# A change to a kernel

A Trainium2 kernel in raw Bass. Each change is traced through the code before it is run; then its result is given, and at the end why.

## The inputs

From the reference program:

~~~python
D_MODEL = 1024
BATCH = 1
SEQ = 256
DEPTH = 1
GROUP_HEADS = 4
HEAD_DIM = 64
GROUP_WIDTH = GROUP_HEADS * HEAD_DIM
N_GROUPS = 4
D_MIX = N_GROUPS * GROUP_WIDTH
IN_SIZES = (GROUP_WIDTH, GROUP_WIDTH, GROUP_WIDTH, GROUP_WIDTH, GROUP_HEADS, GROUP_HEADS, GROUP_WIDTH, GROUP_WIDTH, GROUP_WIDTH, GROUP_WIDTH, GROUP_WIDTH, GROUP_WIDTH, GROUP_WIDTH, GROUP_WIDTH, GROUP_WIDTH, GROUP_WIDTH)
N_IN = sum(IN_SIZES)
MLSTM_F_OFFSET = 4 * GROUP_WIDTH + GROUP_HEADS
MLSTM_CHUNK = 64
HGRN_CHUNK = 64
SCONV_WIDTH = 3
MOBA_BLOCK = 256
MOBA_TOPK = 3
MOBA_QCHUNK = 32
REL_BUCKETS = 32
REL_MAX_DIST = 128
N_MEM = 256
CROSS_HEADS = 4
CROSS_HEAD_DIM = 128
CROSS_WIDTH = CROSS_HEADS * CROSS_HEAD_DIM
D_FF = 2816
FFN_CONV_WIDTH = 3
RMS_EPS = 1e-6
NEG_BIG = -1e30
FOX_HEADS = 8
NSA_HEADS = 8
NSA_GROUPS = 2
NSA_HPG = NSA_HEADS // NSA_GROUPS
BRANCH_WIDTH = 512
N_BRANCH = 2
N_NSA_BRANCH = 3
ROPE_DIM = HEAD_DIM // 4
ROPE_THETA = 500000.0
Q_BLOCK = 128
CMP_LEN = 32
def setup_inputs(seed=0):
    out = dict(first_inputs(seed))
    for name, value in second_inputs(seed + 1).items():
        if name != "x":
            out[name + "_2"] = value
    return out
def setup_inputs(seed=0):
    import zlib
    import numpy as np
    out = dict(_drawn_inputs(seed))
    spreads = {}
    factors = {'mlstm_norm': 3.443,
     'hgrn_norm': 3.324,
     'ffn_conv_b': 8.0,
     'norm_mix_2': 8.0,
     'fox_f_bias_2': 64.0,
     'nsa_cmp_pos_2': 8.0,
     'norm_ffn_2': 8.0,
     'peer_u_2': 2.932,
     'norm_final_2': 8.122}
    for name, (base, spread) in spreads.items():
        noise = np.random.default_rng([zlib.crc32(name.encode()), seed]).standard_normal(out[name].shape)
        drawn = base * np.exp(spread * noise) if base else spread * noise
        out[name] = jnp.asarray(drawn.astype(out[name].dtype))
    for name, factor in factors.items():
        out[name] = (out[name] * factor).astype(out[name].dtype)
    return out
~~~

## The kernel

This version passes the check below. Parts that the changes do not touch are left out, as marked.

~~~python
from contextlib import ExitStack
import numpy as np
import concourse.bass as bass
from concourse import mybir
P = 128
T = 256
NT = T // P
DM = 1024
KC = DM // P
PC = 1024
NR = 4
NB = 4
HD = 64
# ... lines 14 to 17 left out
NCMP = 15
# ... lines 19 to 28 left out
GW = 256
O_MQ, O_MK, O_MV, O_MO = 0, GW, 2 * GW, 3 * GW
O_GI, O_GF = 4 * GW, 4 * GW + 4
O_C = 4 * GW + 8
O_CB, O_CC, O_CH, O_AQ, O_AK, O_AV, O_HQ, O_HF, O_HI, O_HG = (O_C + k * GW for k in range(10))
T1 = [("hf", O_HF), ("hq", O_HQ), ("mq", O_MQ), ("mk", O_MK), ("aq", O_AQ), ("ak", O_AK),
# ... lines 35 to 50 left out
COLS = {}
# ... lines 52 to 94 left out
ATT1 = att_units("moba")
ATT2 = att_units("cross")
ATT3 = att_units("fox") + att_units("cmp") + att_units("slc") + att_units("win")
UNITS = ATT1 + ATT2 + ATT3
HALF_AT = [22 * k // 14 for k in range(14)]
def merge_halves(i):
    return [(1 + k // 2, k % 2) for k, step in enumerate(HALF_AT) if step == i]
def merge_feeds(i):
    return [1 + k // 2 for k, step in enumerate(HALF_AT) if k % 2 and max(step, HALF_AT[k - 1] + 1) == i]
LV = 8
MEM = [("ck", 0), ("ck", 1), ("cv", 0), ("cv", 1)]
IN1 = [("T1", i) for i in range(len(T1))] + [("R1", i) for i in range(len(R1))]
Y_ORDER = (0, 2, 1)
EVEN_ODD = {2: (0, 1), 4: (0, 2, 1, 3)}
def jobs():
# ... lines 110 to 131 left out
    def slot(k):
        job(IN1[k], "t1_copied" if IN1[k][0] == "T1" else "r1_copied")
# ... lines 134 to 139 left out
    job(("bias",), "relvec_copied")
# ... lines 141 to 204 left out
JOBS = jobs()
JOB = {name: n for n, (name, _, _) in enumerate(JOBS)}
def build(nc, a):
    with ExitStack() as ctx:
        sems = {}
        def S(name):
            if name not in sems:
                sems[name] = ctx.enter_context(nc.semaphore(name))
            return sems[name]
        BASE = -(-nc.sbuf_base // 32) * 32
        def sb(name, at, n, dt=F32):
# ... lines 216 to 220 left out
        at = 160 + wide
# ... lines 222 to 242 left out
            def take(self, n):
                at, self.at = self.at, self.at + -(-n // 8) * 8
                assert self.at <= AREA, (self.at, AREA)
                return area[:, at:at + n]
        def K(name, lo=0, n=None):
            at, w = CONST[name]
            if at < 256:
                return fixc[:, at + lo:at + (w if n is None else lo + n)]
            at -= 256
            return const[:, at + lo:at + (w if n is None else lo + n)]
        def C(name, lo=0, n=1):
            at, _ = COLS[name]
            return cols[:, at + lo:at + lo + n]
        ident = K("ident")
        pl = Place(0)
# ... lines 258 to 264 left out
        squared = att[:, 0:DM]
        stage = pl.at
        def split(name, pl, n):
            at = AREA_AT + pl.at
# ... lines 269 to 276 stand in the diff
        rows1 = pl.take(7 * GW)
        relb = pl.take(4 * 384)
        rel0 = relb[:, 0:512].rearrange("p (h s) -> p h s", h=4)
        rel1 = relb[:, 512:1536].rearrange("p (h s) -> p h s", h=4)
        ckT = pl.take(4 * T).rearrange("p (k t) -> p k t", k=4)
        cv = pl.take(NT * 512).rearrange("p (t n) -> p t n", t=NT)
        ya = pl.take(NT * GW).rearrange("p (t n) -> p t n", t=NT)
# ... lines 284 to 291 stand in the diff
        hk = pl.take(512)
        memr = area[:, pl.at - NT * DM:pl.at].rearrange("p (t d) -> p t d", t=NT)
        pad = pl.take(2 * 258).rearrange("p (k t) -> p k t", k=2)
        oc = hgD
        relv = gain[:, 0:512]
        sel4 = pl.take(512).rearrange("p (h t) -> p h t", h=4)
        cqT = t1[:, 0:4]
        pl = Place(stage)
        hidh, hidl = (z.rearrange("p (k t) -> p k t", k=FC) for z in split("hid", pl, FC * T))
        ht = pl.take(T)
        gpad = pl.take(2 * 258).rearrange("p (k t) -> p k t", k=2)
        fa = pl.take(2 * T).rearrange("p (k t) -> p k t", k=2)
        pl = Place(stage)
# ... lines 305 to 311 stand in the diff
        fv = pl.take(NT * 512).rearrange("p (t n) -> p t n", t=NT)
        vv = pl.take(NT * 256).rearrange("p (t n) -> p t n", t=NT)
        ng = pl.take(NT * 24).rearrange("p (t n) -> p t n", t=NT)
        rt = pl.take(2 * 512).rearrange("p (b n) -> p b n", b=2)
# ... lines 316 to 318 left out
        ckc = pl.take(96).rearrange("p (k n) -> p k n", k=3)
# ... lines 320 to 323 left out
        crow = ott[0:2 * NCMP].rearrange("p (j s n) -> p j s n", j=2, s=2)
        mg = pl.take(NT * 2 * DM).rearrange("p (t b n) -> p t b n", t=NT, b=2)
        pl = Place(stage)
# ... lines 327 to 338 left out
        pl = Place(0)
# ... lines 340 to 345 left out
        pl = Place(free)
        hot = pl.take(2 * 2 * 4 * NKEY).rearrange("p (b s q n) -> p b s q n", b=2, s=2, q=4)
        hm3 = hm.rearrange("p t (h d) -> p t h d", h=4)
# ... lines 349 to 366 left out
        def stepper(eng, chain):
            counts = {}
            def link(ins, name=chain):
                counts[name] = counts.get(name, 0) + 1
                ins.then_inc(S(name), 1)
                eng.wait_ge(S(name), counts[name])
            return link
# ... lines 374 to 376 left out
        def _(sp):
# ... lines 378 to 401 left out
        def _(pe):
            mm = nc.tensor.matmul
            def bank(name):
                n = JOB[name]
                if n >= NB:
                    _, sem, value = JOBS[n - NB]
# ... lines 408 to 412 left out
            def fence(ins):
                fences[0] += 1
                ins.then_inc(S("pe_fence"), 1)
                pe.wait_ge(S("pe_fence"), fences[0])
# ... lines 417 to 420 left out
            def mm3(out, w, x, first, last, q=0):
                ins = mm(out, w[0], x[0], start=first, stop=False)
                if q > 0:
                    ins.then_inc(S("piece_free"), 1)
                mm(out, w[0], x[1], start=False, stop=False)
                return mm(out, w[1], x[0], start=False, stop=last)
# ... lines 427 to 438 left out
            def proj_fresh(name, key, k):
                b = bank(name).rearrange("p (k t) -> p k t", k=2)
                q, r = piece(key, 0)
                for c in range(KC):
# ... lines 443 to 445 left out
                    ins = mm(b[:, 0, :], wh, XH[:, c, :], start=c == 0, stop=False)
                    if c == 0 and q > 0:
                        ins.then_inc(S("piece_free"), 1)
                    mm(b[:, 0, :], wl, XH[:, c, :], start=False, stop=False)
                for c in range(KC):
                    if c % 4 == 0:
                        pe.wait_ge(S("xT_ready"), 4 * k + 3 + c // 4)
                    wh, _ = part(r, lambda z: z[:, c * P:(c + 1) * P])
                    mm(b[:, 0, :], wh, XL[:, c, :], start=False, stop=c == KC - 1)
# ... lines 455 to 467 left out
            def proj_R(name, key):
                b = bank(name).rearrange("p (t n) -> p t n", t=2)
                (q0, r0), (q1, r1_) = piece(key, 0), piece(key, 1)
                for t in range(NT):
                    tok = slice(t * P, (t + 1) * P)
                    for c in range(KC):
                        k = c % 4
                        q = q0 if (t, c) == (0, 0) else q1 if (t, c) == (1, 4) else 0
                        ins = mm3(b[:, t, :], (XH[:, c, tok], XL[:, c, tok]),
# ... lines 477 to 479 left out
            def proj_acc(use, keys, src):
                last = 2 * len(keys) - 1
                def products(c, q, r, t, free):
                    for n in range(2):
                        tok = slice(t * P, (t + 1) * P)
                        ins = mm3(acc[:, t, n, :], (src[0][:, c, tok], src[1][:, c, tok]),
# ... lines 486 to 488 left out
                for i, key in enumerate(keys[:-1]):
# ... lines 490 to 500 left out
                for t in range(NT):
                    for k, (q, r) in enumerate(held):
                        ins = products(last - 1 + k, q, r, t, t == k)
                    ins.then_inc(S("acc_ready"), 1)
            def merge_half(j, t):
# ... lines 506 to 508 left out
                tok = slice(t * P, (t + 1) * P)
                (q0, r0), (q1, r1_) = piece(("merge", j), 0), piece(("merge", j), 1)
                for c in range(KC):
                    k = c % 4
                    q = q0 if (t, c) == (0, 0) else q1 if (t, c) == (1, 4) else 0
                    ins = mm3(b, (XH[:, c, tok], XL[:, c, tok]),
# ... lines 515 to 530 left out
            def score(u):
                kind, t, heads, n = UNITS[u]
                if kind == "cmp":
                    pe.wait_ge(S("roped_all"), 1)
                    pe.wait_ge(S("cmpk_ready"), 1)
                b = bank(("score", u))
# ... lines 537 to 560 stand in the diff
                b = bank(("turn", u))
                pe.wait_ge(S("att_exp"), u + 1)
                k = min(n, P)
                for i in range(len(heads) * n // k):
                    ins = nc.tensor.transpose(b[0:k, i * P:(i + 1) * P], attP[:, u % 2, i * k:(i + 1) * k], ident)
                done(ins, ("turn", u))
            def pv(u):
# ... lines 568 to 574 left out
                d = P if kind == "cross" else HD
                for i, h in enumerate(heads):
                    for j in range(nk):
                        if kind == "moba":
                            v = RR["av"][:, j, h * HD:(h + 1) * HD]
                        elif kind == "cross":
                            v = cv[:, j, h * P:(h + 1) * P]
                        elif kind == "fox":
                            v = fv[:, j, h * HD:(h + 1) * HD]
                        elif kind == "cmp":
                            v = cvr[0:NCMP, h // 4, :]
                        else:
                            at = (0 if kind == "slc" else P) + (h // 4) * HD
                            v = vv[:, j, at:at + HD]
                        ins = mm(b[:, i * d:(i + 1) * d], attT[0:k, u % 2, (i * nk + j) * P:(i * nk + j + 1) * P], v,
# ... lines 590 to 611 left out
            def input_slot(n):
                if n == 0:
                    proj_fresh(IN1[n], IN1[n], 0)
                else:
                    (proj_T if IN1[n][0] == "T1" else proj_R)(IN1[n], IN1[n])
            def level(lv):
                pe.wait_ge(S("hg_x"), lv + 1)
                for t in range(NT):
                    b = bank(("hG", lv, t))
                    for h in EVEN_ODD[4]:
                        if h == 1:
                            fence(ins)
                        r = slice((h % 2) * HD, (h % 2) * HD + HD)
                        at = (h // 2) * T + t * P
                        if lv == 0:
                            ks, qs = hk[r, at:at + P], TT["hq"][r, h // 2, t * P:(t + 1) * P]
                        else:
                            ks = qs = hgX[r, lv % 2, at:at + P]
                        ins = mm(b[:, h * P:(h + 1) * P], ks, qs, start=True, stop=True)
                    done(ins, ("hG", lv, t))
            ML = [(0, [0, 1], slice(0, T)), (0, [2, 3], slice(0, T)), (1, [0, 1, 2, 3], slice(P, T))]
            def mlstm_unit(u):
                s, heads, tok = ML[u]
# ... lines 635 to 649 stand in the diff
            pe.wait_ge(S("gw_split"), 1)
            gw1 = tuple(z[:, 0:64].rearrange("p (c n) -> p c n", c=KC) for z in (gwh, gwl))
            b = bank(("gate",)).rearrange("p (k t) -> p k t", k=2)
            for k in range(2):
# ... lines 654 to 657 left out
            done(mm(bank(("bias",))[0:4, :], C("rel", 0, 4)[0:33], K("oh")[0:33], start=True, stop=True), ("bias",))
# ... lines 659 to 667 left out
            for h in EVEN_ODD[4]:
                if h == 1:
                    fence(ins)
                r = slice((h % 2) * HD, (h % 2) * HD + HD)
                at = (h // 2) * T
                ins = mm(b[:, h * P:(h + 1) * P], hgX[r, LV % 2, at:at + P], hgX[r, LV % 2, at + P:at + T],
# ... lines 674 to 678 left out
            for q in range(2):
                for t in range(NT):
                    i = 2 * q + t
                    ins = nc.tensor.transpose(b[:, 4 * i:4 * i + 4], gi[0:4, 2 + q, t * P:(t + 1) * P], ident[0:4, 0:4])
            done(ins, ("mgT",))
            pe.wait_ge(S("sel_ready"), 1)
            pe.wait_ge(S("t1_copied"), len(T1))
# ... lines 686 to 693 left out
            for t in range(NT):
                b = bank(("mO", t))
                for h in range(4):
                    o = b[:, h * 65:(h + 1) * 65]
                    w0 = WT[:, h // 2, (h % 2) * T + t * P:(h % 2) * T + (t + 1) * P]
                    ins = mm(o, w0, v1[:, 0, h, :], start=True, stop=t == 0)
                    if t:
                        ins = mm(o, WT[:, 2, h * P:(h + 1) * P], v1[:, 1, h, :], start=False, stop=True)
                done(ins, ("mO", t))
            pe.wait_ge(S("hg_off"), 1)
            for t in range(NT):
                b = bank(("hO", t))
                for h in range(4):
                    o = b[:, h * HD:(h + 1) * HD]
                    ins = mm(o, hgA[:, t, h, :], RR["hi"][:, t, h * HD:(h + 1) * HD], start=True, stop=t == 0)
                    if t:
                        ins = mm(o, hgA[:, 2, h, :], RR["hi"][:, 0, h * HD:(h + 1) * HD], start=False, stop=True)
                done(ins, ("hO", t))
            attention(ATT1, 0)
            for i in Y_ORDER:
                src, sem, v = ((hm, "hn_done", 1), (ya, "att_out", len(ATT1)), (ho, "hn_done", 2))[i]
# ... lines 715 to 736 left out
            for i, key in enumerate(T2):
# ... lines 738 to 756 left out
            for i in range(3):
                b = bank(("rope", i)).rearrange("p (k t) -> p k t", k=2)
                for k in range(2):
                    ins = mm(b[:, k, :], K("rot"), t2[:, 2 * i + k, :], start=True, stop=True)
                done(ins, ("rope", i))
            pe.wait_ge(S("kw_split"), 1)
            b = bank(("crow",))[0:2 * NCMP].rearrange("p (j s n) -> p j s n", j=2, s=2)
            for j in range(2):
                for k in range(2):
                    q, r = piece(("cw1", j), k)
                    for i in range(8):
                        lp = 8 * k + i
                        rows = halves[:, :, r, i * P:(i + 1) * P]
                        ins = mm(b[:, j], kwh[:, j, lp, :], rows, start=lp == 0, stop=False)
                        if i == 0:
                            ins.then_inc(S("piece_free"), 1)
                        ins = mm(b[:, j], kwl[:, j, lp, :], rows, start=False, stop=lp == 15)
# ... lines 774 to 778 left out
            for j in range(2):
                for s in range(2):
                    ins = mm(b[:, 32 * j:32 * j + 30], crow[:, j, s], ident[0:30, 0:30], start=s == 0, stop=s == 1)
# ... lines 782 to 784 left out
            done(mm(bank(("ck2",))[:, 0:30], C("w2k", 0, 128), chid[:, 0, 0:30], start=True, stop=True), ("ck2",))
            def compressed_keys():
                pe.wait_ge(S("ck2_done"), 1)
                done(mm(bank(("crot",))[:, 0:30], K("rot"), ckc[:, 0, 0:30], start=True, stop=True), ("crot",))
                b = bank(("cv2",))
                for g in range(2):
                    ins = mm(b[0:NCMP, g * HD:(g + 1) * HD], chid[:, 1, g * NCMP:(g + 1) * NCMP], C("w2v", 0, 64),
# ... lines 792 to 819 left out
            for t in range(NT):
                for q in range(4):
                    b = bank(("ps", t, q))
                    for k in range(4):
                        ins = mm(b[:, k * P:(k + 1) * P], pqT[:, 4 * q + k, t * P:(t + 1) * P], keys[:, 4 * q + k, :],
# ... lines 825 to 858 left out
            for q in range(NB):
                _, sem, value = JOBS[n0 - NB + q]
# ... lines 861 to 863 left out
            for t in range(NT):
                with pe.Fori(AHEAD_TABLE // 8 * t, AHEAD_TABLE // 8 * (t + 1)) as i:
                    for j in range(8):
# ... lines 867 to 869 left out
                        for k in range(4):
                            ins = mm(ring[:, j % NB, k * NKEY:(k + 1) * NKEY], hot[:, j % 2, 0, k, :],
# ... lines 872 to 879 left out
            def hidden(q, r, b):
                pe.wait_ge(S("lo_ready"), q + 1)
                for c in range(KC):
                    w = part(r, lambda z: z[:, c * P:(c + 1) * P])
                    ins = mm(ring[:, b, 0:T], w[0], XH[:, c, :], start=c == 0, stop=False)
                    if c == 0:
                        ins.then_inc(S("piece_free"), 1)
                    mm(ring[:, b, 0:T], w[0], XL[:, c, :], start=False, stop=False)
                    ins = mm(ring[:, b, 0:T], w[1], XH[:, c, :], start=False, stop=c == KC - 1)
                ins.then_inc(S("ex_hidden"), 1)
            def spread(n, b, q, r, start=False, stop=False):
                pe.wait_ge(S("lo_ready"), q + 1)
                pe.wait_ge(S("ex_coef"), n + 3)
                for t in range(NT):
                    tok = slice(t * P, (t + 1) * P)
                    for n_ in range(2):
                        v = part(r, lambda z: z[:, n_ * 512:(n_ + 1) * 512])
                        o = acc[:, t, n_, :]
                        ins = mm(o, ch[:, b % 2, tok], v[0], start=start, stop=False, skip_group_check=not start)
                        if (t, n_) == (0, 0):
                            ins.then_inc(S("piece_free"), 1)
                        mm(o, ch[:, b % 2, tok], v[1], start=False, stop=False, skip_group_check=True)
                        ins = mm(o, cl[:, b % 2, tok], v[0], start=False, stop=stop)
# ... lines 903 to 922 left out
        def _(act):
            link = stepper(act, "act_step")
# ... lines 925 to 927 left out
            def root_of(src, t, out):
                at = ss[:, t:t + 1] if out is rms else ss[:, NT + t:NT + t + 1]
                link(A(squared, src, ACT.Square, accum_out=at))
                link(A(out[:, t:t + 1], at, ACT.Sqrt, scale=1.0 / DM, bias=eps), "rms")
# ... lines 932 to 950 left out
            def norm_T(k, g):
                for j in range(4):
                    t, h = j // 2, j % 2
                    b = got(act, ("xn", k, j))
                    for i in range(4):
                        c = 4 * h + i
                        ins = A(XH[:, c, t * P:(t + 1) * P], b[:, i * P:(i + 1) * P], ACT.Copy, scale=C(g, c))
# ... lines 958 to 969 left out
            def attention(units, u0):
                for i in range(len(units) + 1):
                    if i < len(units):
# ... lines 973 to 975 left out
                        for k in range(len(heads)):
                            ins = A(attP[:, u % 2, k * n:(k + 1) * n], attS[:, u % 2, k * n:(k + 1) * n], ACT.Exp,
                                    bias=amx[:, u % 4, k:k + 1], accum_out=asum[:, u % 4, k:k + 1])
                        link(ins, "att_exp")
                    if units is ATT3 and i == 0:
                        link(A(cvr[0:NCMP].rearrange("p g d -> p (g d)"), got(act, ("cv2",))[0:NCMP, 0:P], ACT.Copy),
# ... lines 982 to 1004 left out
            act.dma_start(rows1, bass.AP(a["rows1"].tensor, 0, [[0, P], [1, 7 * GW]])).then_inc(S("ld_rows1"), 16)
# ... lines 1006 to 1018 left out
            norm_T(0, "g_mix")
            act.wait_ge(S("ld_mem"), 16)
            for t in range(NT):
                root_of(memr[:, t, :], t, rms)
# ... lines 1023 to 1028 stand in the diff
            def level_exp(lv):
                act.wait_ge(S("hg_d"), lv)
                link(A(hgD[:, lv % 2, :], hgD[:, lv % 2, :], ACT.Exp), "hg_e")
            def mlstm_exp(u):
                act.wait_ge(S("ml_arg"), u + 1)
# ... lines 1034 to 1038 left out
            link(A(gi[0:4, 0, :], b[0:4, 0, :], ACT.Identity, bias=C("bi")[0:4]))
            link(A(gi[0:4, 1, :], b[0:4, 1, :], ACT.Identity, bias=C("bf")[0:4]), "gates_copied")
            link(A(gi[0:4, 2, :], gi[0:4, 1, :], ACT.Abs))
            link(A(gi[0:4, 2, :], gi[0:4, 2, :], ACT.Exp, scale=-1.0))
            link(A(gi[0:4, 2, :], gi[0:4, 2, :], ACT.Ln, bias=1.0), "ml_ln")
# ... lines 1044 to 1046 left out
            link(A(relv[0:4, :], got(act, ("bias",))[0:4, :], ACT.Copy), "relvec_copied")
# ... lines 1048 to 1054 left out
            link(A(gi[0:4, 3, :], gi[0:4, 7, :], ACT.Exp, scale=-1.0), "ml_em")
            level_exp(1)
            input_copy(3)
            for n in range(4, 11):
                feed(IN1[n])
                level_exp(n - 2)
                if n < len(T1):
# ... lines 1062 to 1118 left out
            for i in range(7):
                feed(T2[i])
                if i == 1:
                    b = got(act, ("gate2",))
                    link(A(cb[0:8, 0, :], b[0:8, 0:T], ACT.Identity, bias=C("foxb")[0:8]), "flog_copied")
# ... lines 1124 to 1126 left out
                    link(A(cb[0:8, 1, :], cb[0:8, 1, :], ACT.Ln, bias=1.0), "fox_ln")
                if i < 4:
                    b = got(act, ("T2", i)).rearrange("p (k t) -> p k t", k=2)
                    c = 2 * (i % 2)
                    A(foxh[0:HD, i // 2, c:c + 2, 0, :], b[0:HD], ACT.Copy)
                    link(A(foxh[HD:P, i // 2, c:c + 2, 1, :], b[HD:P], ACT.Copy), "t2_copied")
                else:
                    copy_job(("T2", i), t2[:, 2 * i - 8:2 * i - 6, :], "t2_copied")
                if i == 1:
                    link(A(ng, got(act, ("ngT",))[:, 0:64].rearrange("p (t n) -> p t n", t=NT)[:, :, 8:32], ACT.Copy), "ng_ready")
            for j, name in enumerate((("kc",), ("vc",))):
                feed(name)
                b = got(act, name).rearrange("p (k t) -> p k t", k=2)
                A(kc2[0:HD, j, :, :], b[0:HD], ACT.Copy)
                A(kc2[HD:P, j, :, T - 1:T], b[HD:P, :, T - 1:T], ACT.Copy)
                link(A(kc2[HD:P, j, :, 0:T - 1], b[HD:P, :, 1:T], ACT.Copy), "t2_copied")
# ... lines 1143 to 1149 left out
            link(A(crow.rearrange("p j s n -> p (j s n)"), got(act, ("crow",))[0:2 * NCMP], ACT.Copy), "crow_copied")
# ... lines 1151 to 1157 left out
            link(A(ckc[:, 0, 0:30], got(act, ("ck2",))[:, 0:30], ACT.Copy), "ck2_done")
# ... lines 1159 to 1255 left out
            act.wait_ge(S("x_wanted"), 1)
            load_gain(3, gain)
            root_ready()
            x_roots(5)
# ... lines 1260 to 1269 stand in the diff
            def decays(k):
                return cb[0:8, k, :].unsqueeze(1).to_broadcast([8, 4, T])
            G.tensor_copy(foxh[64:72, 1, :, 0, :], heads(0)).then_inc(S("fox_rows"), 1)
            G.tensor_copy(foxh[0:8, 1, :, 1, :], heads(1)).then_inc(S("fox_rows"), 1)
            G.tensor_copy(foxh[96:104, 0, :, 0, :], heads(0)).then_inc(S("fox_rows"), 1)
            G.tensor_copy(foxh[32:40, 0, :, 1, :], heads(1)).then_inc(S("fox_rows"), 1)
            pool.wait_ge(S("fox_decay"), 1)
            G.tensor_copy(foxh[64:72, 0, :, 0, :], decays(4)).then_inc(S("fox_rows"), 1)
            G.tensor_copy(foxh[0:8, 0, :, 1, :], decays(4)).then_inc(S("fox_rows"), 1)
            G.tensor_copy(foxh[96:104, 1, :, 0, :], decays(5)).then_inc(S("fox_rows"), 1)
            G.tensor_copy(foxh[32:40, 1, :, 1, :], decays(5)).then_inc(S("fox_rows"), 1)
        @block.vector
        def _(dve):
            link = stepper(dve, "dve_step")
# ... lines 1284 to 1294 left out
            def rest_norm(k, g):
                for j in range(4):
# ... lines 1297 to 1299 left out
                    for i in range(4):
                        c = 4 * h + i
                        at = slice(t * P, (t + 1) * P)
                        ins = stt(out=XL[:, c, at], in0=b[:, i * P:(i + 1) * P], scalar=C(g, c),
# ... lines 1304 to 1318 left out
            def post_norm(use):
                dve.wait_ge(S("ld_gain"), 16 * use)
                for t in range(NT):
# ... lines 1322 to 1324 left out
                    link(tt(x[:, t, :], x[:, t, :], tmp, ALU.add), "resid" if t else "resid_first")
            def attention(units, u0):
                for i in range(len(units) + 2):
                    if i < len(units):
# ... lines 1329 to 1335 left out
                        scale = P ** -0.5 if kind == "cross" else HD ** -0.5
                        if kind == "moba":
                            bias = (rel0 if t == 0 else rel1)[:, heads[0]:heads[0] + m, :]
                        elif kind == "cmp":
                            bias = K("maskC", t * NCMP, NCMP).unsqueeze(1).to_broadcast([P, m, n])
                        else:
                            bias = K("maskR", t * 256, n).unsqueeze(1).to_broadcast([P, m, n])
                        if kind == "cross":
                            link(ts(o, b, scale, None, ALU.mult), "att_scaled")
                        else:
                            link(stt(out=o, in0=b, scalar=scale, in1=bias, op0=ALU.mult, op1=ALU.add), "att_scaled")
# ... lines 1347 to 1354 stand in the diff
                        if i == 0:
                            head_norm(0, hm, rows1[:, 5 * GW:6 * GW], RR["mo"])
                        if i == 1:
                            head_norm(1, ho, rows1[:, 6 * GW:7 * GW], RR["hg"])
# ... lines 1359 to 1361 left out
                    if i >= 2:
# ... lines 1363 to 1365 left out
                        d = P if kind == "cross" else HD
                        dve.wait_ge(S("att_exp"), u + 1)
                        link(V.reciprocal(ars[:, 0:m], asum[:, u % 4, 0:m]))
                        if kind in ("cmp", "slc", "win"):
                            g = ng[:, t, :].rearrange("p (h k) -> p h k", k=3)[:, heads[0]:heads[0] + m,
                                                                              ("cmp", "slc", "win").index(kind)]
                            link(tt(ars[:, 0:m], ars[:, 0:m], g, ALU.mult))
                            if kind == "cmp":
                                link(ts(ars[:, 0:m], ars[:, 0:m], K("valid", t, 1), None, ALU.mult))
                        b = got(dve, ("pv", u))[:, 0:m * d].rearrange("p (h d) -> p h d", h=m)
                        r = ars[:, 0:m].unsqueeze(2).to_broadcast([P, m, d])
                        at = slice(heads[0] * d, (heads[0] + m) * d)
                        dst = {"moba": ya, "cross": oc, "fox": ofox}.get(kind, onsa)[:, t, at]
                        dst3 = dst.rearrange("p (h d) -> p h d", h=m)
                        if kind in ("slc", "win"):
                            o = ott[:, 0:m * d]
                            link(tt(o.rearrange("p (h d) -> p h d", h=m), b, r, ALU.mult))
                            link(tt(dst, dst, o, ALU.add), "att_out")
                        else:
                            link(tt(dst3, b, r, ALU.mult), "att_out")
            def head_sums(k, src):
# ... lines 1387 to 1389 left out
                link(V.tensor_reduce(hnm[k], sq, AX.X, ALU.add))
                link(ts(hnm[k], hnm[k], 1.0 / HD, EPS, ALU.mult, ALU.add), "hn_ms")
            def head_norm(k, src, g, gates):
# ... lines 1393 to 1395 left out
                link(tt(s8, s8, hnm[k].unsqueeze(2).to_broadcast([P, 8, HD]), ALU.mult))
                link(tt(src, src, g.unsqueeze(1).to_broadcast([P, NT, GW]), ALU.mult))
# ... lines 1398 to 1405 left out
            dve.wait_ge(S("gwh_ready"), 1)
            gw = cols[:, COLS["wg1"][0]:COLS["wg1"][0] + 320]
            link(tt(gwl, gw, gwh.bitcast(F32), ALU.subtract), "gw_split")
            normed(memr, rms)
# ... lines 1410 to 1415 stand in the diff
            feed(("T1", 0))
            feed(("T1", 1))
            dve.wait_ge(S("ml_ln"), 1)
            link(ts(row[3], row[1], 0.0, None, ALU.min))
            link(tt(row[3], row[3], row[2], ALU.subtract))
            link(V.memset(row[7], 1.0))
            link(V.tensor_tensor_scan(row[4], row[7], row[3], 0.0, ALU.mult, ALU.add))
            link(tt(row[2], row[0], row[4], ALU.subtract))
            link(V.memset(row[7], 0.0))
            feed(("T1", 2))
            link(V.tensor_tensor_scan(row[5], row[7], row[2], 0.0, ALU.max, ALU.max))
            link(ts(row[6], row[5], -1.0, None, ALU.mult))
            link(tt(row[7], row[4], row[5], ALU.add), "ml_rows")
# ... lines 1429 to 1432 left out
            link(ts(lbw[:, 0:2], lbw[:, 6:8], -1.0, 1.0, ALU.mult, ALU.add))
            dve.wait_ge(S("t1_copied"), 2)
            g = TT["hf"].rearrange("p c t -> p (c t)")
            hq = TT["hq"].rearrange("p c t -> p (c t)")
            for c in range(2):
                link(ts(TT["hf"][:, c, :], TT["hf"][:, c, :], lbw[:, c:c + 1], lbw[:, 6 + c:7 + c], ALU.mult, ALU.add))
            link(ts(hgX[:, 0, :], g, 1e-18, None, ALU.max), "hg_f")
            link(ts(hk, g, -1.0, 1.0, ALU.mult, ALU.add), "hg_x")
            def exponents(lv):
# ... lines 1442 to 1452 left out
                else:
# ... lines 1454 to 1457 left out
                    tt(Dv[:, :, 3, :], gv[:, :, 3, :], last[2], ALU.add)
                    link(tt(Dv[:, :, 0, :], last[0], gv[:, :, 0, :], ALU.subtract))
                    link(tt(Dv[:, :, 0, :], Dv[:, :, 0, :], last[1], ALU.add), "hg_d")
# ... lines 1461 to 1468 left out
            def kept(lv):
                for t in range(NT):
                    b = got(dve, ("hG", lv, t)).rearrange("p (h t) -> p h t", h=4)
                    mask = K("lvl", lv * P, P).bitcast(U32).unsqueeze(1).to_broadcast([P, 4, P])
                    link(V.copy_predicated(hgA[:, t], mask, b), "hg_kept")
            def row_copy(i):
                name = R1[i][0]
                b = got(dve, ("R1", i)).rearrange("p (t n) -> p t n", t=2)
                bias = rows1[:, i * GW:(i + 1) * GW]
                if name == "mv":
                    for t in range(NT):
                        ins = tt(v1[:, t, :, 0:HD], b[:, t, :].rearrange("p (h d) -> p h d", h=4),
                                 bias.rearrange("p (h d) -> p h d", h=4), ALU.add)
                        link(ins, "r1_copied" if t else "dve_step")
                else:
                    link(tt(RR[name], b, bias.unsqueeze(1).to_broadcast([P, NT, GW]), ALU.add), "r1_copied")
            feed(IN1[3])
            dve.wait_ge(S("hg_ln"), 1)
            link(V.tensor_tensor_scan(g, K("reset"), hgX[:, 1, :], 0.0, ALU.mult, ALU.add))
# ... lines 1488 to 1501 left out
            ML = [(0, [0, 1], T), (0, [2, 3], T), (1, [0, 1, 2, 3], P)]
            def mlstm_arg(u):
                s, heads, n = ML[u]
                b = got(dve, ("mD", u))
                for i, h in enumerate(heads):
                    ins = stt(out=EW[:, u % 2, i * n:(i + 1) * n], in0=b[:, i * n:(i + 1) * n], scalar=rc[:, 0, s, h:h + 1],
                              in1=K("maskT", 0, n), op0=ALU.add, op1=ALU.add)
                link(ins, "ml_arg")
            def mlstm_weight(u):
                dve.wait_ge(S("ml_exp"), u + 1)
                link(stt(out=WT[:, u, :], in0=got(dve, ("mQK", u)), scalar=HD ** -0.5, in1=EW[:, u % 2, :],
# ... lines 1513 to 1517 left out
            dve.wait_ge(S("t1_copied"), 9)
            link(V.memset(pad[:, :, 0:2], 0.0))
            link(tt(pad[:, :, 2:258], TT["cc"], TT["ch"], ALU.mult))
            for c in range(2):
                o = yc[:, c, :]
                link(ts(o, pad[:, c, 0:256], C("sconv", c), None, ALU.mult))
                link(stt(out=o, in0=pad[:, c, 1:257], scalar=C("sconv", 2 + c), in1=o, op0=ALU.mult, op1=ALU.add))
                link(stt(out=o, in0=pad[:, c, 2:258], scalar=C("sconv", 4 + c), in1=o, op0=ALU.mult, op1=ALU.add))
            link(tt(yc, yc, TT["cb"], ALU.mult), "dve_step")
# ... lines 1527 to 1534 left out
            for t in range(NT):
# ... lines 1536 to 1539 left out
                link(tt(hm3[:, t], b[:, :, 0:HD], den[:, 4:8].unsqueeze(2).to_broadcast([P, 4, HD]), ALU.mult), "ml_h")
            head_sums(0, hm)
            for t in range(NT):
                link(V.tensor_copy(ho[:, t, :], got(dve, ("hO", t))[:, 0:GW]), "hg_out")
            head_sums(1, ho)
# ... lines 1545 to 1567 left out
            for f in range(FC + 1):
                if f < FC:
# ... lines 1570 to 1572 left out
                    link(ts(o, p[:, 0:256], C("fconv", f), C("fb", f), ALU.mult, ALU.add))
                    link(stt(out=o, in0=p[:, 1:257], scalar=C("fconv", 22 + f), in1=o, op0=ALU.mult, op1=ALU.add))
                    link(stt(out=o, in0=p[:, 2:258], scalar=C("fconv", 44 + f), in1=o, op0=ALU.mult, op1=ALU.add),
# ... lines 1576 to 1595 left out
            link(V.tensor_tensor_scan(r8[3], r8[4], r8[2], 0.0, ALU.mult, ALU.add))
            link(ts(r8[4], r8[3], HD ** 0.5, None, ALU.mult))
            link(ts(r8[5], r8[3], -HD ** 0.5, None, ALU.mult), "fox_decay")
# ... lines 1599 to 1604 left out
            for j in range(2):
                for half in range(2):
                    v = kc2[:, j].rearrange("p g (a l e) -> p e l a g", l=8, e=2)[:, 0, :, half:half + NCMP, :]
                    at = slice(8 * half, 8 * half + 8)
                    pos = C("pos", 0, 64).rearrange("p (j l g) -> p j l g", j=2, l=16)[:, j, at, :]
                    link(tt(kw[:, j, at], v, pos.unsqueeze(2).to_broadcast([P, 8, NCMP, 2]), ALU.add))
# ... lines 1611 to 1615 left out
            dve.wait_ge(S("ng_ready"), 1)
            def roped(i):
                b = got(dve, ("rope", i)).rearrange("p (k t) -> p k t", k=2)
                o = t2[:, 2 * i:2 * i + 2, :]
# ... lines 1620 to 1626 stand in the diff
            roped(1)
            roped(2)
            feed(("merge", 0))
            attention(ATT3, len(ATT1) + len(ATT2))
# ... lines 1631 to 1633 left out
            for br in range(2):
                feed(("branch", 2 * br))
                feed(("branch", 2 * br + 1))
                for t in range(NT):
# ... lines 1638 to 1640 left out
                    if br:
                        link(tt(mg[:, t, 0, :], mg[:, t, 0, :], mg[:, t, 1, :], ALU.add), "merged")
            for i in range(4):
                b = got(dve, ("mT", i)).rearrange("p (c t) -> p c t", c=4)
                dve.wait_ge(S("mTh_ready"), i + 1)
                at = (slice(None), slice(4 * (i % 2), 4 * (i % 2) + 4), slice(i // 2 * P, (i // 2 + 1) * P))
# ... lines 1647 to 1649 left out
            for t in range(NT):
                dve.wait_ge(S("acc_ready"), NT * 5 + t + 1)
                link(tt(x[:, t, :], x[:, t, :], accf[:, t, :], ALU.add), "resid" if t else "resid_first")
# ... lines 1653 to 1665 left out
            for t in range(NT):
# ... lines 1667 to 1694 left out
                for h in range(PH):
                    ins = tt(cand[:, h, :].rearrange("p (a b) -> p a b", a=TOPK),
                             top[:, 2 * h, :].unsqueeze(2).to_broadcast([P, TOPK, TOPK]),
                             top[:, 2 * h + 1, :].unsqueeze(1).to_broadcast([P, TOPK, TOPK]), ALU.add)
# ... lines 1699 to 1718 left out
                link(tt(best, best, wneg.unsqueeze(2).to_broadcast([P, PH, TOPK]), ALU.add), "best_ready")
# ... lines 1720 to 1722 left out
                for side in range(2):
                    link(tt(pick.rearrange("p h k j -> p (h k) j"),
                            part[:, side].rearrange("p h k -> p (h k)").unsqueeze(2).to_broadcast([P, P, TOPK]),
                            K("iota16").unsqueeze(1).to_broadcast([P, P, TOPK]), ALU.is_equal))
# ... lines 1727 to 1730 left out
                    link(V.tensor_reduce(rout[:, side, :], pick.rearrange("p h k j -> p (h k) j"), AX.X, ALU.add))
# ... lines 1732 to 1734 left out
                link(V.tensor_reduce(wsum, best, AX.X, ALU.add))
# ... lines 1736 to 1740 left out
            for t in range(NT):
                with dve.Fori(AHEAD_TABLE // 8 * t, AHEAD_TABLE // 8 * (t + 1)) as i:
                    for j in range(8):
                        dve.wait_ge(S("hot_used"), 8 * i + j + 1)
                        for k in range(4):
                            def at(r):
                                return rT[:, r, bass.ds(32 * i + (4 * j + k), 1)]
                            ts(hot[:, j % 2, 0, k, :], K("iota"), at(0), at(2), ALU.is_equal, ALU.mult)
                        tt(hot[:, j % 2, 1], K("iota").unsqueeze(1).to_broadcast([P, 4, NKEY]),
# ... lines 1750 to 1810 left out
        at, w = CONST[name]
# ... lines 1812 to 1885 left out
        kind, i = key[0], (key[1] if len(key) > 1 else 0)
        s = span(256 * i)
        if kind in ("T1", "R1"):
            return chunked(w1, span((T1 if kind == "T1" else R1)[i][1]))
        if kind in ("ck", "cv", "cq"):
# ... lines 1891 to 1899 left out
        if kind in ("fq", "fk", "fv"):
# ... lines 1901 to 1905 left out
        if kind in ("kc", "vc"):
# ... lines 1907 to 1928 left out
        at, w = COLS[name]
# ... lines 1930 to 1963 left out
~~~

## The check

Each version is built for the chip and then run in the instruction-level simulator with its race detector on. The run must end, and the outputs must be finite and agree with the reference within bounds. A version can fail by a data race, a semaphore race, a deadlock, NaN or inf, wrong values, a read of memory that it has not written, or a refusal by the build. The simulator fills memory that was never written with NaN and refuses most reads of bytes that still belong to an earlier tile. The race detector takes semaphore waits and drains, with what follows from them, as order. Queue order serves between TensorE's matmuls and transposes, except in the row-tile case below; on another engine it does not order a compute instruction's write after an earlier compute instruction's read, whatever the distance. It also counts as data races, when nothing orders them, two engines on one PSUM bank and 32-partition quadrant, reads included; two matmuls from different row tiles of one tiling mode into one bank and quadrant; and two Pool instructions in which different Q7 cores both read or both write the same 16 partitions, the cores being counted from each operand's start partition. A wait on an engine's compute instruction covers its earlier compute instructions. Most reads of SBUF or PSUM bytes last written under another tensor's name are refused, padding included.

## Change 1, to the kernel above

~~~diff
--- before.py
+++ after.py
@@ -269,8 +269,10 @@
             pl.take(2 * n)
             return sb(name + "h", at, n, F32R), sb(name + "l", at + n, n, F32R)
         yc = pl.take(2 * T).rearrange("p (c t) -> p c t", c=2)
-        t1 = pl.take(18 * T).rearrange("p (k t) -> p k t", k=18)
-        TT = {name: t1[:, 2 * i:2 * i + 2, :] for i, (name, _) in enumerate(T1)}
+        t1 = pl.take(14 * T).rearrange("p (k t) -> p k t", k=14)
+        akz = pl.take(4 * T).rearrange("p (h t) -> p h t", h=4)
+        TT = {name: t1[:, 2 * i:2 * i + 2, :]
+              for i, name in enumerate(name for name, _ in T1 if name not in ("mk", "ak"))}
         v1 = pl.take(NT * 4 * 65).rearrange("p (t h d) -> p t h d", t=NT, h=4)
         r1 = pl.take(4 * NT * GW).rearrange("p (k t n) -> p k t n", k=4, t=NT)
         RR = {"hi": r1[:, 0], "av": r1[:, 1], "mo": r1[:, 2], "hg": r1[:, 3]}
@@ -284,8 +286,9 @@
         gi = pl.take(8 * T).rearrange("p (k t) -> p k t", k=8)
         ml = att[:, 0:5 * 512].rearrange("p (k n) -> p k n", k=5)
         EW, WT = ml[:, 0:2], ml[:, 2:5]
-        hm = pl.take(NT * GW).rearrange("p (t n) -> p t n", t=NT)
-        ho = pl.take(NT * GW).rearrange("p (t n) -> p t n", t=NT)
+        hmo = pl.take(2 * NT * GW)
+        hm, ho = (hmo[:, k * NT * GW:(k + 1) * NT * GW].rearrange("p (t n) -> p t n", t=NT) for k in range(2))
+        mkz = hmo.rearrange("p (h t) -> p h t", h=4)
         hgD = pl.take(1024).rearrange("p (b n) -> p b n", b=2)
         hgX = pl.take(1024).rearrange("p (b n) -> p b n", b=2)
         hgA = pl.take(3 * 512).rearrange("p (k h t) -> p k h t", k=3, h=4)
@@ -305,7 +308,8 @@
         fox = pl.take(16 * T).rearrange("p (s h t) -> p s h t", s=2, h=8)
         foxh = fox.rearrange("p s (c e) t -> p s c e t", e=2)
         t2 = pl.take(6 * T).rearrange("p (k t) -> p k t", k=6)
-        nqT, kkT = t2[:, 0:4], t2[:, 4:6]
+        nqT = t2[:, 0:4]
+        kkz = pl.take(4 * T).rearrange("p (g k t) -> p g k t", g=2, k=2)
         kc2 = pl.take(4 * T).rearrange("p (j g t) -> p j g t", j=2, g=2)
         kw = pl.take(2 * 16 * 2 * NCMP).rearrange("p (j l n g) -> p j l n g", j=2, l=16, n=NCMP)
         kwh, kwl = (z.rearrange("p (j l n) -> p j l n", j=2, l=16) for z in split("kw", pl, 2 * 16 * 2 * NCMP))
@@ -537,24 +541,20 @@
                 tok = slice(t * P, (t + 1) * P)
                 for i in EVEN_ODD[len(heads)]:
                     h = heads[i]
-                    if i == 1 and kind == "moba":
-                        fence(ins)
                     o = b[:, i * n:(i + 1) * n]
-                    r = slice((h % 2) * HD, (h % 2) * HD + HD)
                     if kind == "moba":
-                        ins = mm(o, TT["aq"][r, h // 2, tok], TT["ak"][r, h // 2, 0:n], start=True, stop=True)
+                        ins = mm(o, TT["aq"][:, h // 2, tok], akz[:, h, 0:n], start=True, stop=True)
                     elif kind == "cross":
                         ins = mm(o, cqT[:, h, tok], ckT[:, h, :], start=True, stop=True)
                     elif kind == "fox":
                         ins = mm(o, fox[:, 0, h, tok], fox[:, 1, h, 0:n], start=True, stop=True)
                     else:
                         g, hp = h // 4, h % 4
-                        r = slice(g * HD, g * HD + HD)
                         if kind == "cmp":
-                            k = ckc[r, 2, g * NCMP:(g + 1) * NCMP]
+                            k = ckc[:, 2, g * NCMP:(g + 1) * NCMP]
                         else:
-                            k = kkT[r, 0 if kind == "slc" else 1, 0:n]
-                        ins = mm(o, nqT[r, hp, tok], k, start=True, stop=True)
+                            k = kkz[:, g, 0 if kind == "slc" else 1, 0:n]
+                        ins = mm(o, nqT[:, hp, tok], k, start=True, stop=True)
                 done(ins, ("score", u))
             def turn(u):
                 kind, t, heads, n = UNITS[u]
@@ -635,15 +635,12 @@
                 n = tok.stop - tok.start
                 b = bank(("mD", u))
                 for i, h in enumerate(heads):
-                    ins = mm(b[:, i * n:(i + 1) * n], sel4[0:4, h, :], gi[0:4, 6, tok], start=True, stop=True)
+                    ins = mm(b[:, i * n:(i + 1) * n], sel4[:, h, :], gi[:, 6, tok], start=True, stop=True)
                 done(ins, ("mD", u))
                 b = bank(("mQK", u))
                 for i in EVEN_ODD[len(heads)]:
                     h = heads[i]
-                    if i == 1:
-                        fence(ins)
-                    r = slice((h % 2) * HD, (h % 2) * HD + HD)
-                    ins = mm(b[:, i * n:(i + 1) * n], TT["mk"][r, h // 2, s * P:(s + 1) * P], TT["mq"][r, h // 2, tok],
+                    ins = mm(b[:, i * n:(i + 1) * n], mkz[:, h, s * P:(s + 1) * P], TT["mq"][:, h // 2, tok],
                              start=True, stop=True)
                 done(ins, ("mQK", u))
             input_slot(0)
@@ -1023,6 +1020,15 @@
             def input_copy(i):
                 name = T1[i][0]
                 b = got(act, ("T1", i)).rearrange("p (k t) -> p k t", k=2)
+                if name in ("mk", "ak"):
+                    if i == 3:
+                        act.wait_ge(S("pad_zero"), 4)
+                    for h in range(4):
+                        r = slice((h % 2) * HD, (h % 2) * HD + HD)
+                        ins = A((mkz if name == "mk" else akz)[r, h, :], b[r, h // 2, :], ACT.Identity,
+                                bias=C("b1", 2 * i + h // 2)[r])
+                    link(ins, "t1_copied")
+                    return
                 func = {"hf": ACT.Sigmoid, "hq": ACT.Silu}.get(name, ACT.Identity)
                 A(TT[name][:, 0, :], b[:, 0, :], func, bias=C("b1", 2 * i))
                 link(A(TT[name][:, 1, :], b[:, 1, :], func, bias=C("b1", 2 * i + 1)), "t1_copied")
@@ -1260,10 +1266,20 @@
         @block.gpsimd
         def _(pool):
             G = nc.gpsimd
+            link = stepper(pool, "pool_step")
+            link(G.memset(sel4, 0.0), "row_zero")
+            link(G.memset(gi[:, 6, :], 0.0), "row_zero")
+            for z in (mkz, akz):
+                ze = z.rearrange("p (c e) t -> p c e t", e=2)
+                link(G.memset(ze[HD:P, :, 0, :], 0.0), "pad_zero")
+                link(G.memset(ze[0:HD, :, 1, :], 0.0), "pad_zero")
             pool.wait_ge(S("acc_ready"), NT * 3)
             for s in range(2):
                 G.memset(foxh[HD:P, s, :, 0, :], 0.0).then_inc(S("fox_zero"), 1)
                 G.memset(foxh[0:HD, s, :, 1, :], 0.0).then_inc(S("fox_zero"), 1)
+            link(G.memset(kkz[HD:P, 0], 0.0), "key_zero")
+            link(G.memset(kkz[0:HD, 1], 0.0), "key_zero")
+            link(G.memset(ckc[:, 2, :], 0.0), "key_zero")
             pool.wait_ge(S("fox_zero"), 4)
             def heads(e):
                 return ident[0:8, 0:8].rearrange("p (c e) -> p c e", e=2)[:, :, e].unsqueeze(2).to_broadcast([8, 4, T])
@@ -1347,8 +1363,11 @@
                         link(V.tensor_reduce(amx[:, u % 4, 0:m], o, AX.X, ALU.max, negate=True), "att_max")
                     if units is ATT3 and i == 0:
                         link(tt(ckc[:, 1, 0:30], got(dve, ("crot",))[:, 0:30], K("sinc"), ALU.mult), "crot_done")
-                        link(tt(ckc[:, 2, 0:30], ckc[:, 0, 0:30], K("cosc"), ALU.mult))
-                        link(tt(ckc[:, 2, 0:30], ckc[:, 2, 0:30], ckc[:, 1, 0:30], ALU.add), "cmpk_ready")
+                        link(tt(ckc[:, 0, 0:30], ckc[:, 0, 0:30], K("cosc"), ALU.mult))
+                        for g in range(2):
+                            at, c = slice(g * HD, g * HD + HD), slice(g * NCMP, (g + 1) * NCMP)
+                            ins = tt(ckc[at, 2, c], ckc[at, 0, c], ckc[at, 1, c], ALU.add)
+                        link(ins, "cmpk_ready")
                     if units is ATT1:
                         if i < len(MEM):
                             feed(MEM[i])
@@ -1410,6 +1429,7 @@
             dve.wait_ge(S("ld_const"), 16)
             dve.wait_ge(S("ld_masks"), 16)
             link(V.memset(C("rel", 0, 4)[32:33], NEG), "rel_ready")
+            dve.wait_ge(S("row_zero"), 2)
             link(V.tensor_copy(sel4[0:4], ident[0:4, 0:4].unsqueeze(2).to_broadcast([4, 4, P])), "sel_ready")
             link(tt(lbw[:, 0:2], C("lb", 0, 2), C("lb", 0, 2), ALU.subtract), "lb_shift")
             row = [gi[0:4, k, :] for k in range(8)]
@@ -1620,7 +1640,14 @@
                 r = rt[:, i % 2, :].rearrange("p (k t) -> p k t", k=2)
                 link(tt(r, b, K("sinq").unsqueeze(1).to_broadcast([P, 2, T]), ALU.mult), "roped")
                 link(tt(o, o, K("cosq").unsqueeze(1).to_broadcast([P, 2, T]), ALU.mult))
-                link(tt(o, o, r, ALU.add), "roped_all" if i == 2 else "dve_step")
+                if i < 2:
+                    link(tt(o, o, r, ALU.add))
+                else:
+                    dve.wait_ge(S("key_zero"), 3)
+                    for g in range(2):
+                        at = slice(g * HD, g * HD + HD)
+                        ins = tt(kkz[at, g], o[at], r[at], ALU.add)
+                    link(ins, "roped_all")
             feed(("cw1", 0))
             roped(0)
             feed(("cw1", 1))
~~~

### Trace

Step 1. Hunks in order.
- `t1` shrinks from 18 to 14 slots; `akz` takes 4*T; `TT` loses `mk` and `ak`.
- `hmo` holds `hm` and `ho`; `mkz` is a second view of it.
- `kkT` goes; `kkz` adds 4*T to the third layout.
- `score`: the moba fence goes; operands span 128 partitions with `akz`, `kkz`, `ckc[:, 2]`.
- `mlstm_unit`: mD reads all of `sel4` and `gi` row 6; mQK reads `mkz`; its fence goes.
- `input_copy`: `mk` and `ak` take four half-partition activations, with a wait on `pad_zero`.
- Pool: nine memsets with `row_zero`, `pad_zero`, `key_zero`.
- DVE: `ckc` rotation, a `row_zero` wait, and `roped(2)` into `kkz`.

Step 2. Layout of the first stage. 14*256 + 4*256 = 4608 = 18*256, so nothing after `akz` moves. `T1` has nine names; without two, seven remain, using slots 0 to 13. `cqT = t1[:, 0:4]` still covers hf and hq. `hmo` is 2*2*256 = 1024 columns, and `mkz` is 4*256 = 1024. `memr` ends after `hk` and is 2048 wide: hk 512 plus hgA 1536, so it does not reach `hmo`.

Step 3. Third layout space. Growth is 1024 columns, 4 KiB. The printed takes sum to 4096+1536+1024+1024+960+1920+1024+512+48+1024+96+4096 = 17360, while the first layout from the same `stage` takes 512+4608+520+2048+1792+1536+1024+1024+512+2048+1024+1024+1024+1536+512+520+512 = 21776. That leaves 4416 columns for unseen takes in lines 316-318 and 320-323. The total cannot be formed, so a remnant of doubt stays here.

Step 4. Are the zero halves of `mkz` right? `ze` splits h as (c e). For e=0 (heads 0, 2) partitions 64-127 are zeroed; for e=1, partitions 0-63. `input_copy` writes head 0 to 0:64, head 1 to 64:128, head 3 to 64:128 of index 3. Halves are complementary. Bias is `C("b1", 2 * i + h // 2)[r]`: for mk, i=3, columns 6,6,7,7; for ak, i=5, columns 10,10,11,11. These match the generic path.

Step 5. Who orders those zeros for PE? ACT executes `act.wait_ge(S("pad_zero"), 4)` at i == 3, before ak at i == 5. Pool raises `pad_zero` four times, with no earlier wait on another engine, so there is no cycle. PE waits `t1_copied` for `len(T1)` before the mlstm matmuls, and moba comes later on that queue. `t1_copied` still rises once per input, on the last of four activations; a wait on it covers the first three, so the PSUM bank is also released properly.

Step 6. `mkz` against `hm` and `ho`. DVE first writes `hm3[:, t]` from the mO bank. mO follows all mQK units, since its stationary `WT` comes from them through `mlstm_weight`. `ho` is written after hO, issued later still. The alias would corrupt keys if `hm` were filled earlier, but `got(dve, ("hO", t))` and the mO read prevent that. Pool's zero writes also precede through the ACT wait.

Step 7. mD with 128 partitions. Could partitions 4-127 be unwritten? `link(G.memset(sel4, 0.0), "row_zero")` and the memset of `gi[:, 6, :]` cover both operands. DVE waits `row_zero` 2 before copying `sel4[0:4]`, and `row[6]` is computed later on DVE. Other gi rows are read only at 0:4. The first three partitions' selection is unchanged, and the rest add 0*0. PE waits `sel_ready`, which follows `row_zero`; the wait for `ml_rows` is presumably in omitted lines and was needed before too.

Step 8. Removed fences. `fence` uses a running counter, so the remaining calls stay consistent. The removed ones separated row tiles 0 and 64 in one bank. Moba and mQK matmuls now all take the full 128 rows, so no pair is from different row tiles; queue order serves. In `level` the K=64 pairs keep their fence.

Step 9. Values in the widened contractions. For moba head 1, `TT["aq"][:, 0, tok]` holds heads 0 and 1, both written and finite; `akz[:, 1]` is zero at 0:64. For nsa head 5, g=1, hp=1: `nqT[:, 1, tok]` meets `kkz[:, 1]`, zero at 0:64. Correct sums result.

Step 10. Pool core rule. `sel4` spans 128 partitions, so core 4 writes 64-79; the next pad memset starting at 64 gives them to core 0. Unordered, that would be a race, but each `link` waits for its own instruction. In the second group, four `foxh` memsets lack a wait between them; all are 64-partition, cores 0-3 as with the `kkz` memsets. `ckc[:, 2, :]` is 128 partitions, with cores 4-7 on 64-127. Does anything order it after the fox memsets? The `key_zero` waits 1 and 2 stand before it, and a wait covers earlier instructions. Its own wait of 3 precedes the tensor copies.

Step 11. `kkz` and `ckc` bytes against older users. `kkz` begins at stage+5632, which is the start of `hidl` if FC is 22. Pool waits `acc_ready` 6, after the FFN down product, so PE has read hid and DVE and ACT writes came before that. `ckc` lies past stage+13168, over first-layout buffers finished earlier on the same chains. Bytes last written under `hidl`: the two memsets and the two adds cover every byte of `kkz`, so no read meets the old name. `kc2`, `kw` and `fv` shift by 1024, but `kc2` is written in full (0:T-1 and T-1:T on the upper half), and `kw`'s loop fills both halves.

Step 12. `roped(2)`. The product on `o` is linked, `r` is linked. DVE waits `key_zero` 3, then adds `o[at]` and `r[at]`, both starting at 0 or both at 64, so the inputs share a quadrant. Index 0 and 1 of k match slc and win. `link(ins, "roped_all")` raises it once; PE waits 1 at cmp, which precedes slc and win.

Step 13. `ckc`. DVE now overwrites slot 0. PE reads slot 0 for crot; `got(dve, ("crot",))` comes first, so that read is done. The cosine product is linked, then two disjoint adds write g=0 at 0:64, columns 0-14, and g=1 at 64:128, columns 15-29. The cross blocks are zero from Pool, and DVE has already met `key_zero` 3 in `roped(2)`. `cmpk_ready` sits on the second add and covers the first. The local `g` and `at` are reassigned before later use in `attention`.

Step 14. Weighing. No printed line leaves an unordered access, an unwritten operand byte or a miscount. The riskiest new access is PE's full-partition read of `mkz`, aliased with `hm` and `ho`; it is closed by `pad_zero` 4 before the copy and by the mO result before `hm` is written. The remaining exposure is the unseen space total of the third layout or an unseen use of a removed name. The forecast is that the version passes.

Verdict before the run: it passes the check (chance of passing: 84 in 100).

### Result

The version passed the check. It also gave the right result on a Trainium2 chip.

## Why change 1 passed

A near version failed with a data race:

~~~text
RaceCondition: Serialization hazard (Pool instruction with Q7 core 4 writing SBUF partitions 64-79 then Pool instruction with Q7 core 0 writing SBUF partitions 64-79): the earlier instruction is Pool instruction #6 and engine Pool is only synchronized with Pool instructions through #4 when the current instruction issues; two Q7 cores both reading, or both writing, the same 16 SBUF partitions at the same time can corrupt data and hang the Pool engine (seen on trn2 hardware). Make the Pool engine wait for the earlier instruction's completion before it issues the current one.
Earlier instruction:
[cut]
~~~

From that version to this one:

~~~diff
--- before.py
+++ after.py
@@ -1267,17 +1267,18 @@
         def _(pool):
             G = nc.gpsimd
-            G.memset(sel4, 0.0).then_inc(S("row_zero"), 1)
-            G.memset(gi[:, 6, :], 0.0).then_inc(S("row_zero"), 1)
+            link = stepper(pool, "pool_step")
+            link(G.memset(sel4, 0.0), "row_zero")
+            link(G.memset(gi[:, 6, :], 0.0), "row_zero")
             for z in (mkz, akz):
                 ze = z.rearrange("p (c e) t -> p c e t", e=2)
-                G.memset(ze[HD:P, :, 0, :], 0.0).then_inc(S("pad_zero"), 1)
-                G.memset(ze[0:HD, :, 1, :], 0.0).then_inc(S("pad_zero"), 1)
+                link(G.memset(ze[HD:P, :, 0, :], 0.0), "pad_zero")
+                link(G.memset(ze[0:HD, :, 1, :], 0.0), "pad_zero")
             pool.wait_ge(S("acc_ready"), NT * 3)
             for s in range(2):
                 G.memset(foxh[HD:P, s, :, 0, :], 0.0).then_inc(S("fox_zero"), 1)
                 G.memset(foxh[0:HD, s, :, 1, :], 0.0).then_inc(S("fox_zero"), 1)
-            G.memset(kkz[HD:P, 0], 0.0).then_inc(S("key_zero"), 1)
-            G.memset(kkz[0:HD, 1], 0.0).then_inc(S("key_zero"), 1)
-            G.memset(ckc[:, 2, :], 0.0).then_inc(S("key_zero"), 1)
+            link(G.memset(kkz[HD:P, 0], 0.0), "key_zero")
+            link(G.memset(kkz[0:HD, 1], 0.0), "key_zero")
+            link(G.memset(ckc[:, 2, :], 0.0), "key_zero")
             pool.wait_ge(S("fox_zero"), 4)
             def heads(e):
~~~

The easiest place to break was the start of the Pool block. `G.memset(sel4, 0.0)` and `G.memset(gi[:, 6, :], 0.0)` span 128 partitions from start 0, so core 4 writes partitions 64-79. The next memset, `ze[HD:P, :, 0, :]` of `mkz`, starts at 64, so core 0 writes those same partitions. By the GPSIMD skill page, consecutive Pool instructions are no barrier between cores. The message states the rule that decides: two cores writing the same 16 partitions need a wait between them.

The near version only raised semaphores with `.then_inc(...)` there, and Pool had no wait between the `gi` memset and the first `mkz` one. Its report, core 4 then core 0 on 64-79, with #6 outstanding and Pool synchronized through #4, likely names the `gi` memset and the first `mkz` one; the message is cut before the operands.

Here `link` carries `eng.wait_ge(S(name), counts[name])`, so each linked memset ends before the next Pool instruction issues. The same line closes the later danger: `ckc[:, 2, :]` also spans 128 partitions, and the copy to `foxh[64:72, 1, :, 0, :]` starts at 64. The near version's `fox_zero` wait did not cover the `ckc` memset, which came after those increments. That later fault alone was not run.

The zero halves make the 128-row contractions exact, and with one row tile the dropped fences are not needed.

The trace in hindsight. Step 10 decided it: it named the core 4 against core 0 overlap on 64-79 and closed it with the wait inside `link`, which is what the near version lacked. Step 7 is false in "the first three partitions' selection": `sel4[0:4]` and the zero fill "partitions 4-127" make it four, 0 to 3. The sums of steps 2, 3 and 11 recount correctly: 17360, 21776, 4416, 5632, 13168. Step 3's doubt about unseen takes and step 14's about an unseen use of a removed name are settled, since the version built and ran. Step 7 rested on a guess that the `ml_rows` wait is in left-out lines, and step 6 on where the `mlstm_unit` calls stand, also left out.

To carry over. When Pool memsets are added with different start partitions, map each operand's cores from its own start and check that a wait on the earlier memset or on a later Pool compute instruction, or an explicit drain, stands wherever two cores write the same 16 partitions; a bare increment does not order them.
